# A change to a kernel

A Trainium2 kernel in raw Bass. Each change is traced through the code before it is run; then its result is given, and at the end why.

## The inputs

From the reference program:

~~~python
D_MODEL = 1024
BATCH = 1
SEQ = 256
DEPTH = 2
DEC_BATCH = 8
DEC_SEQ = 4
PAST_LEN = 256
PAGE_SIZE = 128
HEAD_DIM = 64
H_A = 8
H_B = 8
MIX_W_EVEN = (H_A + H_B) * HEAD_DIM
DIL_PATTERNS = ((128, 1), (512, 4), (2048, 16))
WINDOW_MAX = 2048
DIL_Q_BLOCK = 64
SB_Q_BLOCK = 128
SB_BIAS_INIT = -6.0
H_C = 4
DK_C = 128
DV_C = 128
H_D = 16
P_D = 64
N_D = 64
G_D = 4
D_INNER_D = H_D * P_D
CONV_W = 4
CONV_DIM = D_INNER_D + 2 * G_D * N_D
MIX_W_ODD = H_C * DV_C + D_INNER_D
IN_W_ODD = 2 * H_C * DK_C + 2 * H_C * DV_C + D_INNER_D + CONV_DIM + H_D
CHUNK = 64
D_FF = 2816
N_EXPERTS = 8
TOP_K = 2
D_FF_E = 3584
N_EVEN = (DEPTH + 1) // 2
N_ODD = DEPTH // 2
EPS = 1e-6
kernel_name = 'hybrid_dilated_stickbreak_hgrn2_mamba2_step'
~~~

The reference program's inputs, by name, type and shape:

~~~text
x_prompt: float32 [1, 256, 1024]
x_sample: float32 [8, 4, 1024]
cache_win_k: float32 [8, 1, 256, 8, 64]
cache_win_v: float32 [8, 1, 256, 8, 64]
cache_sb_k: float32 [20, 1, 128, 8, 64]
cache_sb_v: float32 [20, 1, 128, 8, 64]
page_table: int32 [8, 2]
state_hgrn: float32 [8, 1, 4, 128, 128]
state_ssm: float32 [8, 1, 16, 64, 64]
state_conv: float32 [8, 1, 3, 1536]
norm_mix_even: float32 [1, 1024]
w_in_even: float32 [1, 1024, 3072]
w_out_even: float32 [1, 1024, 1024]
sb_bias: float32 [1, 8]
norm_ffn_even: float32 [1, 1024]
w1_ffn: float32 [1, 1024, 2816]
w3_ffn: float32 [1, 1024, 2816]
w2_ffn: float32 [1, 2816, 1024]
norm_mix_odd: float32 [1, 1024]
w_in_odd: float32 [1, 1024, 4624]
hgrn_lb_logits: float32 [2, 512]
hgrn_gain: float32 [1, 512]
conv_w: float32 [1, 4, 1536]
conv_b: float32 [1, 1536]
dt_bias: float32 [1, 16]
a_log: float32 [1, 16]
d_skip: float32 [1, 16]
ssm_gain: float32 [1, 1024]
w_out_odd: float32 [1, 1536, 1024]
norm_ffn_odd: float32 [1, 1024]
w_router: float32 [1, 1024, 8]
we1: float32 [1, 8, 1024, 3584]
we3: float32 [1, 8, 1024, 3584]
we2: float32 [1, 8, 3584, 1024]
norm_final: float32 [1024]
~~~

## The kernel

This version passes the check below. Parts that the changes do not touch are left out, as marked.

~~~python
# ... lines 1 to 4 stand in the diff
F32 = mybir.dt.float32
F32R = mybir.dt.float32r
I32 = mybir.dt.int32
ALU = mybir.AluOpType
ACT = mybir.ActivationFunctionType
AX = mybir.AxisListType.X
P = 128
D = 1024
DC = D // P
TP = 256
NB, NT = 8, 4
TS = NB * NT
T = TP + TS
TILES = ((0, P), (P, P), (TP, TS))
# ... lines 19 to 26 left out
HM = 16
NE = 8
FE = 3584
FEC = FE // P
EPS = 1e-6
# ... lines 32 to 35 left out
CAP = 96
GROUP = 32
# ... lines 38 to 44 left out
FIRST_DOWNS = 4
DOWN_SLOTS = 7
IN_ODD_BLOCKS = (6, 7, 8, 9, 1, 0, 3, 4, 5, 2)
DIL_PATTERNS = ((128, 1), (512, 4), (2048, 16))
VEC = {"norm_mix_even": 0, "norm_ffn_even": 8, "norm_mix_odd": 16, "norm_ffn_odd": 24, "norm_final": 32,
# ... lines 50 to 66 left out
    within = p % GROUP - GROUP
# ... lines 68 to 96 left out
    core = {k: np.asarray(v, np.float32) for k, v in c.items()}
# ... lines 98 to 131 left out
    at, out = 0, {}
# ... lines 133 to 136 left out
class Count:
    def __init__(self, sem):
        self.sem, self.total, self.base = sem, 0, 0
    def up(self, by=1):
        self.total += by
        return self.sem, by
    def at(self, n):
        assert self.base + n > 0
        return self.sem, self.base + n
    def all(self):
        return self.sem, self.total
class Kernel:
    def __init__(self, nc, ctx, ins, outs, core, attn):
        self.nc, self.ins, self.outs = nc, ins, outs
        self.ctx = ctx
# ... lines 152 to 154 left out
        self.ps = ctx.enter_context(nc.psum_tensor("ps", [P, 8, 512], F32))
        self.residual = self.sb(ctx, "residual", [P, DC, T])
        self.act = self.sb(ctx, "act", [P, DC, T])
        self.core = self.sb(ctx, "core", [P, self.core_n])
# ... lines 159 to 162 left out
    def sb(self, ctx, name, shape, dt=F32, **side):
        return ctx.enter_context(self.nc.sbuf_tensor(name, shape, dt, **side))
# ... lines 165 to 175 left out
    def count(self, name):
# ... lines 177 to 186 stand in the diff
    def const(self, name):
        a, b = self.core_at[name]
        return self.core[:, a:b]
# ... lines 190 to 192 left out
    def weight_blocks(self):
        i = self.ins
        cols = lambda w, a, n: (w[0].rearrange("(k p) n -> p k n", p=P)[:, :, a:a + n], "cols", n)
        rows = lambda w, a, n: (w[0].rearrange("(k p) n -> p k n", p=P)[:, a:a + n, :], "rows", n)
# ... lines 197 to 211 left out
    def stream(self, sp, upto):
        for n in range(self.issued, min(upto, len(self.blocks))):
            src, how, width = self.blocks[n]
# ... lines 215 to 218 left out
            if how == "pair":
                for w, name in enumerate(("w1_ffn", "w3_ffn")):
                    part = self.ins[name][0].rearrange("(k p) n -> p k n", p=P)[:, :, 256 * src:256 * src + 256]
# ... lines 222 to 229 left out
    def __init__(self, k, gain, parts, rstd, lead=0):
        self.k, self.parts, self.rstd, self.first, self.lead = k, parts, rstd, VEC[gain], lead
        self.rounded, self.rest = k.count("x_rounded"), k.count("x_rest")
        self.squared, self.folded, self.summed = k.count("squared"), k.count("sq"), k.count("sum")
        self.mean, self.root = k.count("mean"), k.count("root")
# ... lines 235 to 245 left out
    def square(self, act):
        for n in range(2):
            at = slice(4 * n, 4 * n + 4)
            act.activation(self.k.act[:, at, :], self.k.residual[:, at, :], ACT.Square).then_inc(*self.squared.up())
# ... lines 250 to 302 left out
        at = slice(2 * n, 2 * n + 2)
# ... lines 304 to 309 left out
class GroupNorm:
    def __init__(self, k, x, rs):
        self.k, self.x, self.rs, self.scaled = k, x, rs, k.count("out")
        self.root = k.count("root")
    def roots(self, act, banks):
        for n, bank in enumerate(banks):
            act.activation(self.rs[:, 2 + n, :], self.k.ps[:, bank, 0:T], ACT.Ln, scale=1.0 / 256, bias=EPS).then_inc(*self.root.up())
        for n in range(2):
            act.wait_ge(*self.root.at(n + 1))
            act.activation(self.rs[:, 2 + n, :], self.rs[:, 2 + n, :], ACT.Exp, scale=-0.5).then_inc(*self.root.up())
    def scale(self, dve, j):
        y = self.x[:, j, :]
        if j == 4:
            dve.wait_ge(*self.root.at(4))
        dve.scalar_tensor_tensor(y, y, self.k.vec[:, 52 + j:53 + j], self.rs[:, j // 2, :], ALU.mult, ALU.mult).then_inc(*self.scaled.up())
class Split:
# ... lines 326 to 336 left out
        for h, (n, _, _, _) in enumerate(self.halves):
# ... lines 338 to 352 left out
    def round_hi(self, act, h):
        if h >= len(self.halves):
            return
        n, first, raw, _ = self.halves[h]
# ... lines 357 to 367 left out
    def products(self, pe, out, h, cols, rows, x, first, last, source=None, lo_at=None):
# ... lines 369 to 381 left out
class RouterHead:
    def __init__(self, k, work, early_up):
        self.k, self.early_up = k, early_up
        flat = k.act[:, :, :].rearrange("p c t -> p (c t)")
        self.rows = [flat[:, 0:D], flat[:, D:2 * D]]
        self.wr = flat[:, 2 * D:2 * D + 64].rearrange("p (c e) -> p c e", c=DC)
        self.lg = flat[:, 2 * D + 64:2 * D + 88].rearrange("p (i e) -> p i e", i=3)
        self.chosen = flat[:, 2 * D + 88:2 * D + 112].rearrange("p (i e) -> p i e", i=3)
# ... lines 390 to 397 stand in the diff
        self.wr_in, self.weighted, self.scored, self.turned, self.added, self.step = (k.count(n) for n in (
            "late_in", "weighted", "scored", "turned", "residual_added", "dve_step"))
    def turned_at(self, i, u):
        return self.k.ps[0:TILES[i][1], 1 + 3 * u + i, :]
    def load(self, sp):
        k = self.k
        sp.dma_start(self.wr, k.ins["w_router"][0].rearrange("(c p) e -> p c e", p=P)).then_inc(*self.wr_in.up(16))
        sp.dma_start(self.gain, k.ins["norm_ffn_odd"][0].unsqueeze(0).broadcast_to([P, D])).then_inc(*self.gains_in.up(16))
        sp.dma_start(self.last_gain, k.ins["norm_final"].unsqueeze(0).broadcast_to([P, D])).then_inc(*self.gains_in.up(16))
        for q in range(4):
            src = k.ins["norm_ffn_odd"][0].rearrange("(c q r) -> q c r", q=4, r=GROUP)[q:q + 1]
            sp.dma_start(self.gain_of_quarter[GROUP * q:GROUP * q + GROUP, :].rearrange("p (c r) -> p c r", c=DC), src.broadcast_to([GROUP, DC, GROUP]))\
# ... lines 410 to 420 stand in the diff
        k = self.k
# ... lines 422 to 432 stand in the diff
        for i, (a, n) in enumerate(TILES):
# ... lines 434 to 443 stand in the diff
            self.turn(pe, 0)
            self.turn(pe, 1)
# ... lines 446 to 472 stand in the diff
        def then(ins):
# ... lines 474 to 482 stand in the diff
        then(dve.tensor_tensor(eq[:, :, :, :], other, mine, ALU.is_equal))
        earlier = k.const("earlier_expert").rearrange("p (e f) -> p e f", e=NE).unsqueeze(1).broadcast_to([P, 3, NE, NE])
        then(dve.tensor_tensor(eq[:, :, :, :], eq[:, :, :, :], earlier, ALU.mult))
# ... lines 486 to 493 stand in the diff
    last = len(halves) - 1
    with ExitStack() as s:
# ... lines 496 to 498 left out
        piece = lambda buf, p: buf[:, :, D // PIECES * p:D // PIECES * p + D // PIECES]
        if source:
# ... lines 501 to 507 stand in the diff
                if source:
                    source.store_states(sp)
# ... lines 510 to 515 stand in the diff
                    if h or not norm:
                        sp_.await_hi(pe, h)
                    for m in range(DC):
# ... lines 519 to 525 left out
                        if hidden and h == 0 and m == 2 * ((total - 1) % 4):
                            pe.wait_ge(*hidden.scaled.at(2))
                        if hidden and h == last and m == 0:
                            pe.wait_ge(*hidden.rest.at(1))
# ... lines 530 to 536 left out
            def _(act):
                for h in range(len(halves)):
                    if source and h >= source.made:
                        act.wait_ge(*source.room)
                        act.wait_ge(*norm.scaled.at(2 * (h - source.made) + 2))
                        source.round_pair(act, h)
                    if norm and h == 0:
                        norm.roots(act, source.sum_banks)
                        for p in range(EARLY_PIECES, PIECES):
                            act.copy(piece(sp_.view(sp_.hi, 0), p), piece(halves[0][2], p)).then_inc(*sp_.hi_done.up())
                    elif h >= sp_.made:
                        sp_.round_hi(act, h)
                    if hidden and h == 1:
# ... lines 550 to 557 stand in the diff
                        act.wait_ge(*added.at(m + 1))
                        late.round_chunk(act, m, k.residual[:, m, :])
            @block.vector
            def _(dve):
# ... lines 562 to 582 left out
                for m in range(DC):
                    dve.wait_ge(*half_done.at(last + m + 1))
                    dve.tensor_tensor(k.residual[:, m, :], k.residual[:, m, :], k.ps[:, m, 0:T],
# ... lines 586 to 594 stand in the diff
    return eng.copy(out, in_) if eng.engine == mybir.EngineType.Activation else eng.tensor_copy(out, in_)
def stage_load_qkv(k, qkv, keys, bias, bias8, pages):
# ... lines 597 to 601 left out
    with ExitStack() as s:
        tok = k.sb(s, "tok", [P, 3, D])
        rows = k.sb(s, "rows", [P, P])
        parts = parts_of(k, s, "_qkv", DC)
        rstd = k.sb(s, "rstd_qkv", [P, T])
        const_in, vec_in, x_in, x_late, second_in = (k.count(n) for n in ("const_in", "vec_in", "x_in", "rows_in", "late_in"))
        turned, copied, vec_ready = k.count("turned"), k.count("copied"), k.count("first_ready")
# ... lines 609 to 611 left out
        norm = LateNorm(k, "norm_mix_even", parts, rstd)
        with k.stage() as block:
            sp_.start()
            @block.sync
            def _(sp):
                prompt = ins["x_prompt"][0].rearrange("(t p) d -> p t d", p=P)
                first = ins["w_in_even"][0].rearrange("(k p) n -> p k n", p=P)
# ... lines 619 to 636 left out
                def turn(c):
                    if c >= 6:
                        pe.wait_ge(*copied.at(c - 5))
                        pe.wait_ge(*norm.rest.at(c - 5))
                    for i, (a, n) in enumerate(TILES):
                        mm = pe.transpose(k.ps[:, bank_of(c), a:a + n], tok[0:n, i, P * c:P * c + P], ident[0:n, 0:n])
                    mm.then_inc(*turned.up())
# ... lines 644 to 711 left out
                def keep(c):
                    dve.wait_ge(*norm.rounded.at(c + 1))
                    dve.tensor_copy(k.residual[:, c, :], k.ps[:, bank_of(c), 0:T]).then_inc(*copied.up())
# ... lines 715 to 742 left out
def stage_attention(k, qkv, v_tokens, k_tokens, keys, soft0, prob, x, own, bias, bias8, pages):
# ... lines 744 to 746 left out
    W_S = PAST + TS
# ... lines 748 to 764 left out
        scored, taken, z_ready, exped, shifted, weighed, turned, copied, mixed, out = (k.count(n) for n in (
            "scored", "scores_taken", "z_ready", "exped", "shifted", "weighed", "turned", "copied", "mixed", "mixed_out"))
        copied_late, scaled, summed = k.count("copied_odd"), k.count("scaled"), k.count("summed")
        placed, keys_turned, scored_s, z_ready_s, exped_s, shifted_s, weighed_s, turned_s, copied_s, mixed_s, masked_s, collected_s, out_s = (k.count(n) for n in (
            "placed", "keys_turned", "scored_s", "z_ready_s", "exped_s", "shifted_s", "weighed_s", "turned_s", "copied_s", "mixed_s",
            "masked_s", "collected_s", "out_s"))
        keys_copied = (k.count("keys_copied_act"), k.count("keys_copied_dve"))
        keys_in = [k.count(f"keys_in{b}") for b in range(4)]
        vals_in, pages_in, bias_in, biased, zeroed = (k.count(n) for n in ("vals_in", "pages_in", "bias_in", "row_bias", "zeroed"))
        act_step, dve_step, v_stored = k.count("act_step"), k.count("dve_step"), k.count("stored")
# ... lines 775 to 845 left out
                def turn(i):
                    if i == 0:
                        pe.wait_ge(*weighed.at(1))
                        for eng in range(2):
                            pe.wait_ge(*kv_copied[eng].at(6))
                    if i >= 1:
                        pe.wait_ge(*copied.at(i))
                    if i >= 3:
                        pe.wait_ge(*copied_late.at(sum(steps[n][1] for n in range(i))))
                    if i >= 1:
                        pe.wait_ge(*weighed.at(i + 1))
                    for kt in range(steps[i][1] + 1):
                        for j in range(4):
                            mm = pe.transpose(k.ps[:, 2 + kt, P * j:P * j + P], prob[:, i % 2, j, P * kt:P * kt + P], ident)
                    mm.then_inc(*turned.up())
# ... lines 861 to 999 left out
                def then(ins, sig=dve_step):
                    ins.then_inc(*sig.up())
                    dve.wait_ge(*sig.all())
# ... lines 1003 to 1184 left out
                def then(ins, sig=act_step):
                    ins.then_inc(*sig.up())
                    act.wait_ge(*sig.all())
# ... lines 1188 to 1336 left out
    done, added = k.count("product_done"), k.count("residual_added")
# ... lines 1338 to 1377 left out
    norm.lead = -LAST
class Hidden:
    def __init__(self, k, s, parts, norm):
        self.k, self.parts, self.norm = k, parts, norm
        self.pair = [k.sb(s, f"hidden_pair{n}", [P, 2, T]) for n in range(2)]
        self.done, self.scaled, self.gated, self.made = (k.count(n) for n in ("pair_done", "scaled", "gated", "hidden_made"))
        self.rounded, self.rest, self.before = k.count("rounded"), k.count("rest"), 0
# ... lines 1385 to 1403 left out
    def take(self, dve, m):
        dve.wait_ge(*self.rounded.at(self.nth(m)))
        dve.tensor_tensor(self.parts[1][:, m, :], self.pair[m % 2][:, 1, :], self.parts[0][:, m, :].bitcast(F32), ALU.subtract)\
           .then_inc(*self.rest.up())
def stage_ffn_up(k, norm, weights, hidden):
    first, SUM = 8, 7
# ... lines 1410 to 1470 left out
    hidden.before = FC - 1
Q, F_, V, G, Z, X, DT = 0, 4, 8, 12, 16, 24, 36
# ... lines 1473 to 1476 left out
    first = 25
    done, out = k.count("product_done"), (k.count("even_out"), k.count("odd_out"))
    dt_block, halves, x, rstd, SUM, HELD = IN_ODD_BLOCKS.index(9), in_odd_halves(k), norm.parts, norm.rstd, 6, -norm.lead
# ... lines 1480 to 1485 left out
    lb_max, lb_exp, sigmoids, scaled = (k.count(n) for n in ("lb_max", "lb_exp", "sigmoids", "scaled"))
    old, decay, last = dta["old"], dta["decay"], dta["last"]
    par_in, raw_ready, log_ready, a_ready, dt_done, sums, ended, diffed = (k.count("d_" + n) for n in (
        "par_in", "raw", "log", "a", "dt", "sums", "ended", "diff"))
    act_step, dve_step = k.count("act_step"), k.count("dve_step")
    acum, wend = dta["acum"], dta["wend"]
    f, keep = proj[:, F_:F_ + 4, :], hg["k"]
# ... lines 1493 to 1573 left out
                def then(ins):
                    ins.then_inc(*act_step.up())
                    act.wait_ge(*act_step.all())
# ... lines 1577 to 1633 left out
                def then(ins, sig=dve_step):
                    ins.then_inc(*sig.up())
                    dve.wait_ge(*sig.all())
# ... lines 1637 to 1730 left out
def stage_hgrn(k, proj, hg, mixed_out, dt, dta, par):
    q, v, gate = proj[:, Q:Q + 4, :], proj[:, V:V + 4, :], proj[:, G:G + 4, :]
    k0, q0, decay = hg["k"], hg["q"], dta["decay"]
    dtt, at_s, last = dta["tok"], dta["tok_s"], dta["last"]
# ... lines 1735 to 1738 left out
    dve_step = k.count("dve_step")
    with ExitStack() as s:
# ... lines 1741 to 1788 left out
        SIDE, SUM = (6, 7, 4, 2, 6, 7, 6, 7), (3, 5, 4)
# ... lines 1790 to 1822 left out
                def then(ins, sig=dve_step):
                    ins.then_inc(*sig.up())
                    dve.wait_ge(*sig.all())
# ... lines 1826 to 1911 left out
                def square(n):
                    dst = (prompt_of(sq)[:, 0:512], prompt_of(sq)[:, 512:1024], sample_of(sq))[n]
                    act.wait_ge(*n_["y_dot"].at(n + 1))
                    act.activation(dst, k.ps[:, n, 0:dst.shape[1]], ACT.Square, scale=P ** -0.5).then_inc(*n_["sq"].up())
# ... lines 1916 to 2139 left out
    rows = dta["rows_dram"].ap()[4 * n:4 * n + 4, :].unsqueeze(0).broadcast_to([P, 4, TP])
# ... lines 2141 to 2143 left out
    dtt, at_s, rows, rows_s, ebc = (dta[x] for x in ("tok", "tok_s", "rows", "rows_s", "ebc"))
    first_out = 4
    dve_step = k.count("dve_step")
# ... lines 2147 to 2338 left out
                def then(ins, sig=dve_step):
                    ins.then_inc(*sig.up())
                    dve.wait_ge(*sig.all())
                def score(j):
                    m = dec[j % 4]
                    dve.wait_ge(*n_["exp"].at(j + 1))
                    dve.tensor_tensor(m[:, :, :], m[:, :, :], gm[:, j // 2, :].unsqueeze(1).broadcast_to([P, 2, 384]), ALU.mult)\
                       .then_inc(*n_["scores"].up())
                def take(j):
                    y = mixed_out[:, first_out + j, 0:TP]
                    dve.wait_ge(*n_["y_dot"].at(j + 1))
                    dve.tensor_tensor(y, k.ps[:, 5 + j % 2, 0:TP], proj[:, Z + j, 0:TP], ALU.mult).then_inc(*n_["y_taken"].up())
# ... lines 2351 to 2371 left out
                dve.tensor_tensor(by_skip[:, :, :], k.const("ident").unsqueeze(1).broadcast_to([P, 8, P]),
                                  dta["skip"][:, :].unsqueeze(2).broadcast_to([P, 8, P]), ALU.mult).then_inc(*skip_made.up())
# ... lines 2374 to 2438 left out
                dve.tensor_tensor(mixed_out[:, first_out:first_out + 8, TP:T], ys[:, :, :], proj[:, Z:Z + 8, TP:T], ALU.mult).then_inc(*n_["scaled"].up())
# ... lines 2440 to 2469 left out
                def square(j):
                    act.wait_ge(*n_["y_taken"].at(j + 1))
                    act.activation(dta["sq"][:, j, 0:TP], mixed_out[:, first_out + j, 0:TP], ACT.Square).then_inc(*n_["sq"].up())
# ... lines 2473 to 2526 left out
        source.made, source.room = 2, dta["statep_stored"]
        source.sum_banks = SUM_BANKS[2:]
# ... lines 2529 to 2535 left out
def load_up(k, sp, moe, e, b):
    n, which, c = b // 16, ("we1", "we3")[b // 8 % 2], b % 8
    sp.dma_start(moe["up_ring"][:, c, :], up_block(k, e, n, which, c)).then_inc(k.count(f"up_loaded{c}").sem, 16)
def load_down(k, sp, moe, e, r):
    at = r % DOWN_SLOTS
    dst = moe["down_ring"][:, at, :].rearrange("p (a d) -> p a d", a=2)
    sp.dma_start(dst, down_block(k, e, r)).then_inc(k.count(f"down_loaded{at}").sem, 16)
def gather(k, pool, moe, at):
    xn = moe["xn_dram"].ap().rearrange("t (q n) -> (t q) n", q=4)
# ... lines 2545 to 2551 stand in the diff
    I = ITEMS
    raw, table, pick = (moe[x] for x in ("raw", "table", "pick"))
    lg, chosen, sums = head.lg, head.chosen, head.sums
    with ExitStack() as s:
# ... lines 2556 to 2560 left out
        stat = k.sb(s, "row_stat", [P, 3, 2])
        tok = k.sb(s, "xn_tokens", [P, 3, D])
        rows = [head.rows[0], head.rows[1], tail[:, :]]
        first = [tok[0:n, i, :] for i, (_, n) in enumerate(TILES)]
        slots = k.sb(s, "slots", [P, CAP])
        at_first = k.sb(s, "at_first", [P, 3, CAP])
        rstd = k.sb(s, "rstd_tokens", [P, 3])
# ... lines 2568 to 2594 left out
            "down_used", "xg_ready", "pick_ready", "item_gathered", "y_copied", "y_stored"))
        up_loaded = [k.count(f"up_loaded{c}").sem for c in range(UP_SLOTS)]
# ... lines 2597 to 2607 stand in the diff
            n = TILES[i][1]
# ... lines 2609 to 2615 stand in the diff
                def free_up(i, b):
                    sp.wait_ge(up_used, i * UP + (b - UP_SLOTS + 2))
# ... lines 2618 to 2627 left out
                def starts_of_next(i, e, blocks):
                    for b in blocks:
                        free_up(i, UP + b)
                        load_up(k, sp, moe, e, b)
                def expert(i):
# ... lines 2633 to 2642 stand in the diff
                sp.wait_ge(*tabled.at(1))
# ... lines 2644 to 2647 left out
                last = n_before_last(sp)
# ... lines 2649 to 2671 left out
            def _(pool):
# ... lines 2673 to 2678 left out
                last = n_before_last(pool)
                with pool.Fori(0, last) as i:
                    turn, taken = pool.compute_val(i + 1), pool.compute_val(i + 2)
# ... lines 2682 to 2695 left out
            def _(pe):
                def open_item():
                    pe.wait_ge(silu_done, 1)
                    for g in range(3):
# ... lines 2700 to 2704 left out
                        for c in range(2):
                            pe.wait_ge(up_loaded[c], 16)
                            block_of = head.early_up[:, UP_COLS * c:UP_COLS * c + UP_COLS].rearrange("p (q n) -> p q n", q=4)
                            for q in range(4):
                                mm = pe.matmul(k.ps[32 * q:32 * q + 32, g, 0:FW], xg[:, c, g, :], block_of[:, q, :],
                                               start=c == 0, stop=False, skip_group_check=True)
                            if g == 2:
# ... lines 2712 to 2718 stand in the diff
                        open_item()
# ... lines 2720 to 2750 left out
                def find():
# ... lines 2752 to 2756 left out
                    mm.then_inc(*found.up())
# ... lines 2758 to 2762 left out
                def combine():
                    pe.wait_ge(*own_made.at(6))
                    pe.wait_ge(y_copied, last + 1)
                    pe.wait_ge(item_taken, last + 2)
                    for i, (a, n) in enumerate(TILES):
                        if i == 2:
                            pe.wait_ge(*added.at(7))
                        for g in range(3):
                            for q in range(4):
# ... lines 2772 to 2788 stand in the diff
                            mm = pe.matmul(out, at_first[0:n, i, GROUP * g:GROUP * g + GROUP], by_quarter[:, q, :, :],
                                           start=i == 0, stop=i == 2, skip_group_check=True)
                    mm.then_inc(*found.up())
# ... lines 2792 to 2795 left out
                last = n_before_last(pe)
# ... lines 2797 to 2801 left out
            def _(dve):
# ... lines 2803 to 2806 left out
                def then(ins, sig=dve_step):
                    ins.then_inc(*sig.up())
# ... lines 2809 to 2824 stand in the diff
                    ins = dve.transpose(xg[:, :, g, :], raw[:, g, :].rearrange("p (j r) -> p j r", r=GROUP))
                    if g < 2:
                        ins.then_inc(*half_x.up())
                    else:
                        dve.wait_ge(*half_x.at(3))
# ... lines 2830 to 2836 stand in the diff
                then(dve.scalar_tensor_tensor(rank[:, :, :], cum[:, 0:NE].unsqueeze(1).broadcast_to([P, 3, NE]), float(CAP), rank[:, :, :], ALU.mult, ALU.add))
                dve.scalar_tensor_tensor(spot[:, 0, :, :], rank[:, :, :], -FAR, chosen[:, :, :], ALU.add, ALU.mult).then_inc(*dve_step.up())
                then(dve.scalar_tensor_tensor(spot[:, 1, :, :], rank[:, :, :], 1.0, chosen[:, :, :], ALU.add, ALU.mult))
                dve.tensor_reduce(home[:, 0, :], spot[:, 0, :, :], AX, ALU.min).then_inc(*dve_step.up())
# ... lines 2841 to 2846 left out
                dve.tensor_tensor(at_slot[:, :, :, :], n_past[:, :, :].unsqueeze(3).broadcast_to([P, 2, 3, P]), slot, ALU.is_equal)\
                   .then_inc(*dve_step.up())
# ... lines 2849 to 2905 left out
                last = n_before_last(dve)
# ... lines 2907 to 2912 left out
                for j, (_, n) in enumerate(TILES):
                    if j == 0:
                        dve.wait_ge(*vals_in.at(48))
                    dve.scalar_tensor_tensor(rows[j], first[j], moe["gate"][0:n, 0, j:j + 1], rows[j], ALU.mult, ALU.add)\
                       .then_inc(*added.up())
                dve.wait_ge(*added.at(3))
                dve.wait_ge(*rows_in.at(48))
                for j, (_, n) in enumerate(TILES):
                    dve.scalar_tensor_tensor(rows[j], second[j], moe["gate"][0:n, 1, j:j + 1], rows[j], ALU.mult, ALU.add)\
                       .then_inc(*added.up())
                dve.wait_ge(*added.at(6))
                def add_last(j):
                    n = TILES[j][1]
                    by_quarter = rows[j].rearrange("p (q n) -> p q n", q=4)
                    dve.wait_ge(*combined.at(j + 1))
                    dve.tensor_tensor(by_quarter, k.ps[0:n, 4 * (j % 2):4 * (j % 2) + 4, 0:256], by_quarter, ALU.add).then_inc(*added.up())
                def mean(j):
                    n = TILES[j][1]
                    dve.wait_ge(*squared.at(j + 1))
                    dve.tensor_scalar(stat[0:n, j, 0:1], stat[0:n, j, 0:1], 1.0 / D, EPS, ALU.mult, ALU.add).then_inc(*ready.up())
                def scale(j):
                    n = TILES[j][1]
                    dve.wait_ge(*rooted.at(2 * j + 2))
# ... lines 2936 to 2944 left out
                scale(1)
# ... lines 2946 to 2958 stand in the diff
                    act.wait_ge(*xn_made.at(4 * i + 4))
                    act.dma_start(moe["xn_dram"].ap()[a:a + n, :], tok[0:n, i, :]).then_inc(*stored.up(16))
# ... lines 2961 to 2969 left out
                def copy_y(i):
                    act.wait_ge(down_used, i * DOWN + (DOWN + DOWN_SLOTS))
                    act.copy(y[:, 0:2, :], k.ps[:, 6, :].rearrange("p (g d) -> p g d", g=2)).then_inc(y_copied, 1)
                    act.copy(y[:, 2, :], k.ps[:, 7, 0:256]).then_inc(item_taken, 1)
                last = n_before_last(act)
# ... lines 2975 to 2981 left out
                def square(j):
                    n = TILES[j][1]
                    act.wait_ge(*added.at(6 + j + 1))
                    act.activation(first[j], rows[j], ACT.Square, accum_out=stat[0:n, j, 0:1]).then_inc(*squared.up())
# ... lines 2986 to 2997 left out
def program(nc, ins, outs, core, attn):
    with ExitStack() as ctx:
        k = Kernel(nc, ctx, ins, outs, core, attn)
        with ExitStack() as early:
# ... lines 3002 to 3039 left out
            with ExitStack() as s:
# ... lines 3041 to 3047 left out
                dta = {"acum": acum, "wend": wend, "tok": k.sb(s, "dt_tokens", [P, 2, 48]),
                       "skip": k.sb(s, "skip", [P, 8]), "sq": k.act, "tok_s": k.sb(s, "dt_samples", [P, 3, 2, 2]), "rows_in": [],
                       "rows_dram": nc.dram_tensor("decay_rows", [HM, TP], F32), "rows_s_dram": nc.dram_tensor("decay_rows_s", [HM, TS], F32)}
# ... lines 3051 to 3058 left out
                dta["rows"] = k.sb(s, "decay_rows_all", [P, 2, 4, TP])
# ... lines 3060 to 3066 left out
                mixed_out = k.sb(s, "mixed_out", [P, 12, T])
                stage_hgrn(k, proj, hg, mixed_out, dt, dta, par)
                turned.close()
                with ExitStack() as c:
                    parts = parts_of(k, c, "_hgrn_out", 4)
                    source = SplitInput(k, mixed_out, 12, *([p] for p in parts))
                    with ExitStack() as t:
                        weights = weight_parts(k, t, "_out_odd")
                    source.first_hi = weights[0][0][:, :].rearrange("p (a b) -> p a b", a=2)
# ... lines 3076 to 3089 stand in the diff
        'hgrn_gain', 'conv_w', 'conv_b', 'dt_bias', 'a_log', 'd_skip', 'ssm_gain', 'w_out_odd',
        'norm_ffn_odd', 'w_router', 'we1', 'we3', 'we2', 'norm_final']
# ... lines 3092 to 3094 left out
def kernel(**inputs):
# ... lines 3096 to 3100 left out
    core, attn = shape_constants()
# ... lines 3102 to 3109 left out
    for i, shape in enumerate(_OUTS):
        outs.append(nc.dram_tensor(f"out_{i}_dram", shape, F32, kind="ExternalOutput").ap())
# ... lines 3112 to 3114 left out
~~~

## The check

Each version is built for the chip and then run in the instruction-level simulator with its race detector on. The run must end, and the outputs must be finite and agree with the reference within bounds. A version can fail by a data race, a semaphore race, a deadlock, NaN or inf, wrong values, a read of memory that it has not written, or a refusal by the build. The simulator fills memory that was never written with NaN and refuses most reads of bytes that still belong to an earlier tile.

## Change 1, to the kernel above

~~~diff
--- before.py
+++ after.py
@@ -1,4 +1,4 @@
-from contextlib import ExitStack
+from contextlib import ExitStack, nullcontext
 import concourse.bass as bass
 import numpy as np
 from concourse import mybir
@@ -177,10 +177,10 @@
         if name not in self.counts:
             self.counts[name] = Count(self.ctx.enter_context(self.nc.semaphore(name)))
         return self.counts[name]
-    def stage(self, **how):
+    def stage(self, within=None):
         for c in self.counts.values():
             c.base = c.total
-        return self.nc.Block(**how)
+        return nullcontext(within) if within else self.nc.Block()
     def warm(self, pe, bank, times):
         for _ in range(times):
             pe.matmul(self.ps[:, bank, 0:T], self.const("ident"), self.ones_wide[:, :], start=True, stop=True)
@@ -390,8 +390,10 @@
         self.sums = flat[:, 2 * D + 112:2 * D + 118].rearrange("p (u i) -> p u i", u=2)
         self.gt, self.eq = (work[:, 192 * n:192 * n + 192].rearrange("p (i e f) -> p i e f", i=3, e=NE) for n in range(2))
         self.junk = [work[:, n:n + 512] for n in (512, 1024, 1536)]
-        self.squared, self.kept = k.count("squared"), k.count("copied")
-        self.gain, self.gains_in = k.const("head_pair"), k.count("x_in")
+        self.turned_here = []
+        self.part = work[0:NE, 0:T]
+        self.squared, self.gain, self.gains_in = k.count("squared"), k.const("head_pair"), k.count("x_in")
+        self.part_scored, self.part_kept, self.kept, self.chose = (k.count(x) for x in ("scored_s", "copied_s", "keys_copied_dve", "weighed_s"))
         at = k.core_at["ssd_past"][0]
         self.last_gain = k.core[:, at:at + D]
         self.gain_of_quarter = k.core[:, at + D:at + D + 256]
@@ -410,11 +412,12 @@
               .then_inc(*self.gains_in.up(16))
         for c in range(EARLY_UP):
             sp.dma_start(self.early_up[:, UP_COLS * c:UP_COLS * c + UP_COLS], up_block(k, slice(0, 1), 0, "we1", c)).then_inc(k.count(f"up_loaded{c}").sem, 16)
-        sp.wait_ge(*self.gains_in.at(96))
+        self.gains_here = self.gains_in.at(96)
     def weigh(self, dve):
         gain = self.k.vec[:, VEC["norm_ffn_odd"]:VEC["norm_ffn_odd"] + DC].unsqueeze(2).broadcast_to([P, DC, NE])
         dve.memset(self.sums, 0.0).then_inc(*self.step.up())
         dve.memset(self.lg, 0.0).then_inc(*self.step.up())
+        self.sums_clear = self.step.all()
         dve.wait_ge(*self.wr_in.at(16))
         dve.tensor_tensor(self.wr, self.wr, gain, ALU.mult).then_inc(*self.weighted.up())
     def score(self, pe, c):
@@ -422,11 +425,20 @@
         if c == 0:
             pe.wait_ge(*self.weighted.at(1))
         pe.wait_ge(*self.added.at(c + 1))
+        mm = pe.matmul(k.ps[0:NE, 0, 0:T], self.wr[:, c, :], k.residual[:, c, :], start=c == 0, stop=c == DC - 2)
+        if c == DC - 2:
+            mm.then_inc(*self.part_scored.up())
+            self.part_here = self.part_scored.all()
+    def finish_scores(self, pe):
+        k = self.k
+        pe.wait_ge(*self.part_kept.at(1))
+        pe.wait_ge(*self.added.at(DC))
         for i, (a, n) in enumerate(TILES):
-            mm = pe.matmul(k.ps[0:n, 0, NE * i:NE * i + NE], k.residual[:, c, a:a + n], self.wr[:, c, :],
-                           start=c == 0 and i == 0, stop=c == DC - 1, skip_group_check=True)
-        if c == DC - 1:
-            mm.then_inc(*self.scored.up())
+            out = k.ps[0:n, 0, T + NE * i:T + NE * i + NE]
+            pe.matmul(out, self.part[:, a:a + n], k.const("ident")[0:NE, 0:NE], start=i == 0, stop=False, skip_group_check=True)
+            mm = pe.matmul(out, k.residual[:, DC - 1, a:a + n], self.wr[:, DC - 1, :], start=False, stop=True, skip_group_check=True)
+        mm.then_inc(*self.scored.up())
+        self.scores_here = self.scored.all()
     def turn(self, pe, c):
         k = self.k
         pe.wait_ge(*self.added.at(max(c, 3 if c < 4 else 6) + 1))
@@ -434,10 +446,13 @@
             mm = pe.transpose(self.turned_at(i, c // 4)[:, P * (c % 4):P * (c % 4) + P], k.residual[:, c, a:a + n], k.const("ident"))
         if c % 4 == 3:
             mm.then_inc(*self.turned.up())
+            self.turned_here.append(self.turned.all())
     def follow(self, pe, m):
-        if m == 4:
+        if m == 2:
             self.score(pe, 0)
+        elif m == 3:
             self.score(pe, 1)
+        elif m == 4:
             self.score(pe, 2)
         elif m == 5:
             self.score(pe, 3)
@@ -446,27 +461,30 @@
         elif m == 6:
             self.score(pe, 4)
             self.turn(pe, 2)
+            self.turn(pe, 3)
+        elif m == 7:
             self.score(pe, 5)
-        elif m == 7:
-            self.turn(pe, 3)
             self.score(pe, 6)
-            self.score(pe, 7)
-            for c in range(4, DC):
+            for c in range(4, DC - 1):
                 self.turn(pe, c)
-            self.k.warm(pe, 7, 2)
-    def take(self, act):
-        act.wait_ge(*self.step.at(1))
-        for nth, (i, u) in enumerate(((2, 0), (0, 0), (1, 0), (0, 1), (1, 1), (2, 1))):
-            n = TILES[i][1]
-            act.wait_ge(*self.turned.at(u + 1))
-            if u == 0 and i < 2:
-                act.wait_ge(*self.kept.at(i + 1))
-            if nth >= 3:
-                act.wait_ge(*self.squared.at(nth - 2))
-            act.activation(self.junk[nth % 3][0:n, :], self.turned_at(i, u), ACT.Square, accum_out=self.sums[0:n, u, i:i + 1]).then_inc(*self.squared.up())
+            self.finish_scores(pe)
+            self.turn(pe, DC - 1)
+            self.k.warm(pe, 7, 5)
+    def square(self, act, u):
+        if u == 0:
+            act.wait_ge(*self.sums_clear)
+        for i, (_, n) in enumerate(TILES):
+            act.wait_ge(*self.turned_here[u])
+            if u:
+                act.wait_ge(*self.squared.at(i + 1))
+            act.activation(self.junk[i][0:n, :], self.turned_at(i, u), ACT.Square, accum_out=self.sums[0:n, u, i:i + 1]).then_inc(*self.squared.up())
+    def keep_part(self, dve):
+        dve.wait_ge(*self.part_here)
+        dve.tensor_copy(self.part, self.k.ps[0:NE, 0, 0:T]).then_inc(*self.part_kept.up())
     def keep(self, dve):
-        dve.wait_ge(*self.turned.at(1))
+        dve.wait_ge(*self.turned_here[0])
         for i in range(2):
+            dve.wait_ge(*self.squared.at(i + 1))
             dve.tensor_copy(self.rows[i][:, 0:512], self.turned_at(i, 0)).then_inc(*self.kept.up())
     def choose(self, dve):
         k, lg, gt, eq, chosen = self.k, self.lg, self.gt, self.eq, self.chosen
@@ -474,9 +492,9 @@
             ins.then_inc(*self.step.up())
             dve.wait_ge(*self.step.all())
         dve.wait_ge(*self.step.all())
-        dve.wait_ge(*self.scored.at(1))
-        dve.tensor_copy(lg[0:TS, 2, :], k.ps[0:TS, 0, 16:24]).then_inc(*self.step.up())
-        then(dve.tensor_copy(lg[:, 0:2, :], k.ps[:, 0, 0:16].rearrange("p (i e) -> p i e", i=2)))
+        dve.wait_ge(*self.scores_here)
+        dve.tensor_copy(lg[0:TS, 2, :], k.ps[0:TS, 0, T + 16:T + 24]).then_inc(*self.step.up())
+        then(dve.tensor_copy(lg[:, 0:2, :], k.ps[:, 0, T:T + 16].rearrange("p (i e) -> p i e", i=2)))
         other = lg[:, :, :].unsqueeze(2).broadcast_to([P, 3, NE, NE])
         mine = lg[:, :, :].unsqueeze(3).broadcast_to([P, 3, NE, NE])
         dve.tensor_tensor(gt[:, :, :, :], other, mine, ALU.is_gt).then_inc(*self.step.up())
@@ -486,8 +504,8 @@
         then(dve.tensor_tensor(gt[:, :, :, :], gt[:, :, :, :], eq[:, :, :, :], ALU.add))
         then(dve.tensor_reduce(chosen[:, :, :], gt[:, :, :, :], AX, ALU.add))
         valid = k.const("valid").rearrange("p (i e) -> p i e", i=3)
-        then(dve.scalar_tensor_tensor(chosen[:, :, :], chosen[:, :, :], 2.0, valid, ALU.is_lt, ALU.mult))
-def gemm_rows(k, tag, first, total, x, source=None, norm=None, head=None, weights=None, hidden=None, late=None):
+        dve.scalar_tensor_tensor(chosen[:, :, :], chosen[:, :, :], 2.0, valid, ALU.is_lt, ALU.mult).then_inc(*self.chose.up())
+def gemm_rows(k, tag, first, total, x, source=None, norm=None, head=None, weights=None, hidden=None, late=None, within=None):
     half_done, added = k.count("row_half_done"), k.count("residual_added")
     nblocks, PIECES = -(-total // 4), 4
     halves = row_halves(k, first, total)
@@ -501,7 +519,7 @@
             for part, rest_of_x in zip(source.parts, parts_of(k, s, tag, total - 2 * source.made)):
                 part.bufs.append(rest_of_x)
             x = source.parts
-        with k.stage() as block:
+        with k.stage(within) as block:
             sp_.start()
             @block.sync
             def _(sp):
@@ -510,6 +528,7 @@
                 k.stream(sp, first + nblocks + EARLY_SLOTS)
                 if head:
                     head.load(sp)
+                    head.all_read = half_done.at(last + DC)
             @block.tensor
             def _(pe):
                 for h in range(len(halves)):
@@ -550,8 +569,6 @@
                         hidden.gate(act, total - 1)
                         hidden.round(act, total - 1)
                         act.preload_act_table_set(LOG_EXP)
-                if head:
-                    head.take(act)
                 if late:
                     sp_.round_hi(act, last + 1)
                     for m in range(in_time):
@@ -586,9 +603,6 @@
                                       ALU.add).then_inc(*added.up())
                     if late and 1 <= m <= in_time:
                         late.take_chunk(dve, m - 1, k.residual[:, m - 1, :])
-                if head:
-                    head.keep(dve)
-                    head.choose(dve)
         if late:
             late.lead = -in_time
 def copy(eng, out, in_):
@@ -2545,7 +2559,7 @@
     for g in range(3):
         pool.indirect_dma_start(moe["raw"][:, g, :], None, xn, bass.IndirectOffsetOnAxis(at[:, g:g + 1], 0))\
             .then_inc(k.count("item_gathered").sem, 16)
-def stage_experts(k, moe, head):
+def stage_experts(k, moe, head, within):
     UP, DOWN = 32, 14
     JN = UP_COLS // P
     FW = UP_COLS // 4
@@ -2597,11 +2611,11 @@
         down_loaded = [k.count(f"down_loaded{c}").sem for c in range(DOWN_SLOTS)]
         vals_in, rows_in, added, squared, ready, rooted, done, stored = (k.count(x) for x in (
             "vals_in", "rows_in", "residual_added", "squared", "mean", "root", "normed", "stored"))
-        summed, copied, averaged, inverted, exp_in, exped, ranked, counted, slotted, found = (k.count(x) for x in (
-            "summed", "copied", "scaled", "weighed", "diff", "exped", "ranked", "past_placed", "slotted", "found"))
+        copied, averaged, inverted, exp_in, exped, ranked, counted, slotted, found = (k.count(x) for x in (
+            "copied", "scaled", "weighed", "diff", "exped", "ranked", "past_placed", "slotted", "found"))
         half_x, tabled, xn_made, dve_step = (k.count(x) for x in ("placed", "taps", "tokens_copied", "dve_step"))
         cleared, zeros_in, diagonal, spread, own_made, combined = (k.count(x) for x in (
-            "zeroed", "kv_stored", "turned_s", "mixed_s", "masked_s", "mixed"))
+            "zeroed", "keys_in0", "turned_s", "mixed_s", "masked_s", "mixed"))
         def n_before_last(eng):
             return eng.value_load(table[0:1, ITEMS + 1:ITEMS + 2], min_val=NE - 1, max_val=MAX_ITEMS - 1)
         def homes_of(i):
@@ -2609,7 +2623,8 @@
             at = k.ps[:, 6, 256 * i:256 * i + 256] if i < 2 else k.ps[:, 7, 512 - 2 * TS:512]
             return at.rearrange("p (u t) -> p u t", u=2)
         both_of = k.ps[:, 6, :].rearrange("p (i u t) -> p u i t", i=2, u=2)
-        with k.stage() as block:
+        ranks = k.ps[:, 7, T:T + 24].rearrange("p (i e) -> p i e", i=3)
+        with k.stage(within) as block:
             xn_in = stored.at(48)
             @block.sync
             def _(sp):
@@ -2633,10 +2648,13 @@
                     return bass.ds(sp.value_load(table[0:1, bass.ds(i, 1)], min_val=0, max_val=NE - 1), 1)
                 late = range(DOWN_SLOTS, DOWN)
                 e = slice(0, 1)
+                sp.wait_ge(*head.all_read)
+                for r in range(FIRST_DOWNS):
+                    load_down(k, sp, moe, e, r)
+                sp.wait_ge(*head.chose.at(1))
+                sp.wait_ge(*head.squared.at(6))
                 for b in range(EARLY_UP, UP_SLOTS):
                     load_up(k, sp, moe, e, b)
-                for r in range(FIRST_DOWNS):
-                    load_down(k, sp, moe, e, r)
                 ups(0, e, range(UP_SLOTS, UP))
                 for r in range(FIRST_DOWNS, DOWN_SLOTS):
                     load_down(k, sp, moe, e, r)
@@ -2712,7 +2730,7 @@
                                 mm.then_inc(up_used, 1)
                 def count():
                     for i in range(3):
-                        mm = pe.matmul(k.ps[:, 7, 32:32 + NE], k.const("ones"), chosen[:, i, :], start=i == 0, stop=i == 2)
+                        mm = pe.matmul(k.ps[:, 7, T + 32:T + 32 + NE], k.const("ones"), chosen[:, i, :], start=i == 0, stop=i == 2)
                     mm.then_inc(*counted.up())
                 def item(i, opening=False):
                     if opening:
@@ -2772,17 +2790,16 @@
                                 mm = pe.matmul(k.ps[0:n, 4 * (i % 2) + q, 0:256], own[32 * q:32 * q + 32, g, a:a + n], y[32 * q:32 * q + 32, g, :],
                                                start=g == 0, stop=g == 2)
                         mm.then_inc(*combined.up())
-                for i in range(3):
-                    for e in range(i + 1):
-                        mm = pe.matmul(k.ps[:, 1, NE * i:NE * i + NE], k.const("ones") if e < i else k.const("before"), chosen[:, e, :],
-                                       start=e == 0, stop=e == i)
-                mm.then_inc(*ranked.up())
-                k.warm(pe, 2, 2)
+                pe.wait_ge(*head.chose.at(1))
+                pe.matmul(ranks[:, :, :], k.const("before"), chosen[:, :, :], start=True, stop=False, skip_group_check=True)
+                pe.matmul(ranks[:, 1:3, :], k.const("ones"), chosen[:, 0:1, :].broadcast_to([P, 2, NE]), start=False, stop=False, skip_group_check=True)
+                pe.matmul(ranks[:, 2, :], k.const("ones"), chosen[:, 1, :], start=False, stop=True, skip_group_check=True).then_inc(*ranked.up())
+                k.warm(pe, 1, 2)
                 pe.wait_ge(*slotted.at(3))
                 for g in range(3):
                     for i, (_, n) in enumerate(TILES):
-                        if g == 0 and i != 1:
-                            pe.wait_ge(*copied.at(3 + i // 2))
+                        if g == 0:
+                            pe.wait_ge(*(head.kept.at(3), copied.at(2), copied.at(3))[i])
                         by_quarter = rows[i][0:n, :].rearrange("p (c q r) -> p q c r", c=DC, q=4)
                         for q in range(4):
                             out = k.ps[32 * q:32 * q + 32, (0, 2, 3)[g], 0:256].rearrange("p (c r) -> p c r", c=DC)
@@ -2809,16 +2826,22 @@
                     dve.wait_ge(*sig.all())
                 dve.memset(cum[:, 0:1], 0.0).then_inc(*dve_step.up())
                 ones = k.ones_wide[:, 0:CAP]
-                then(dve.tensor_tensor_scan(slots[:, :], ones, ones, 0.0, ALU.mult, ALU.add))
+                dve.tensor_tensor_scan(slots[:, :], ones, ones, 0.0, ALU.mult, ALU.add).then_inc(*dve_step.up())
+                head.keep_part(dve)
+                head.keep(dve)
+                head.choose(dve)
+                dve.wait_ge(*head.squared.at(6))
                 then(dve.tensor_tensor(rstd[:, :], sums[:, 0, :], sums[:, 1, :], ALU.add))
-                then(dve.tensor_scalar(rstd[:, :], rstd[:, :], 1.0 / D, EPS, ALU.mult, ALU.add), averaged)
+                dve.tensor_scalar(rstd[:, :], rstd[:, :], 1.0 / D, EPS, ALU.mult, ALU.add).then_inc(*averaged.up())
+                dve.wait_ge(*head.turned_here[1])
+                dve.tensor_copy(rows[0][:, 512:D], head.turned_at(0, 1)).then_inc(*head.kept.up())
                 dve.wait_ge(*ranked.at(1))
-                ranks = k.ps[:, 1, 0:24].rearrange("p (i e) -> p i e", i=3)
                 then(dve.scalar_tensor_tensor(spot0[:, :], ranks[:, :, 0], 1.0, chosen[:, :, 0], ALU.add, ALU.mult))
                 dve.wait_ge(*inverted.at(2))
                 for i in range(3):
                     dve.tensor_scalar(at_first[:, i, :], slots[:, :], spot0[:, i:i + 1], rstd[:, i:i + 1], ALU.is_equal, ALU.mult)                       .then_inc(*slotted.up())
                 dve.tensor_copy(rank[:, :, :], ranks).then_inc(*half_x.up())
+                dve.wait_ge(*head.gains_here)
                 for g in range(3):
                     dve.wait_ge(*found.at(g + 1))
                     then(dve.tensor_tensor(raw[:, g, :], k.ps[:, (0, 2, 3)[g], 0:256], head.gain_of_quarter, ALU.mult))
@@ -2830,7 +2853,7 @@
                         ins.then_inc(xg_ready, 1)
                 dve.memset(y[:, :, :], 0.0).then_inc(*cleared.up())
                 dve.wait_ge(*counted.at(1))
-                count = k.ps[:, 7, 32:32 + NE]
+                count = k.ps[:, 7, T + 32:T + 32 + NE]
                 then(dve.tensor_scalar(cnt[:, :], count, float(CAP), 1.0, ALU.is_gt, ALU.add))
                 then(dve.scalar_tensor_tensor(cnt[:, :], count, 2.0 * CAP, cnt[:, :], ALU.is_gt, ALU.add))
                 then(dve.tensor_tensor_scan(cum[:, 1:NE + 1], k.ones_wide[:, 0:NE], cnt[:, :], 0.0, ALU.mult, ALU.add))
@@ -2946,13 +2969,15 @@
                 scale(2)
             @block.scalar
             def _(act):
+                head.square(act, 0)
                 act.copy(tail[:, 0:512], head.turned_at(2, 0)).then_inc(*copied.up())
+                head.square(act, 1)
+                act.copy(rows[1][:, 512:D], head.turned_at(1, 1)).then_inc(*copied.up())
                 act.wait_ge(*averaged.at(1))
                 act.activation(rstd[:, :], rstd[:, :], ACT.Ln).then_inc(*inverted.up())
                 act.wait_ge(*inverted.at(1))
                 act.activation(rstd[:, :], rstd[:, :], ACT.Exp, scale=-0.5).then_inc(*inverted.up())
-                for i in range(3):
-                    act.copy(rows[i][:, 512:D], head.turned_at(i, 1)).then_inc(*copied.up())
+                act.copy(rows[2][:, 512:D], head.turned_at(2, 1)).then_inc(*copied.up())
                 act.wait_ge(*exp_in.at(1))
                 act.activation(gate[:, :, :], gate[:, :, :], ACT.Exp).then_inc(*exped.up())
                 for i, (a, n) in enumerate(TILES):
@@ -3076,14 +3101,15 @@
                     stage_ssd(k, proj, xc, dta, mixed_out, source)
                     k.sb(c, "room_for_weights", [P, 2 * SLOT])
                     head = RouterHead(k, dta["rows"][:, :, :, :].rearrange("p a b t -> p (a b t)"), flat)
-                    gemm_rows(k, "_out_odd", 35, 12, None, source, GroupNorm(k, mixed_out[:, 4:12, :], k.act[:, 0:4, :]), head, weights)
+                    last_block = ctx.enter_context(k.stage())
+                    gemm_rows(k, "_out_odd", 35, 12, None, source, GroupNorm(k, mixed_out[:, 4:12, :], k.act[:, 0:4, :]), head, weights, within=last_block)
         with ExitStack() as s:
             moe = {"raw": k.sb(s, "item_raw", [P, 3, 256]),
                    "pick": k.sb(s, "item_pick", [P, GROUPS], I32),
                    "pick_now": k.sb(s, "item_pick_now", [P, 3], I32), "home": k.sb(s, "item_home", [P, GROUPS], I32), "home_now": k.sb(s, "item_home_now", [P, 3], I32),
                    "gate": k.sb(s, "token_gate", [P, 2, 3]), "table": k.sb(s, "item_table", [1, ITEMS + 2], I32),
                    "xn_dram": nc.dram_tensor("xn_rows", [T, D], F32), "y_dram": nc.dram_tensor("y_rows", [2 * T + CAP, D], F32)}
-            stage_experts(k, moe, head)
+            stage_experts(k, moe, head, last_block)
 _INS = ['x_prompt', 'x_sample', 'cache_win_k', 'cache_win_v', 'cache_sb_k', 'cache_sb_v', 'page_table',
         'state_hgrn', 'state_ssm', 'state_conv', 'norm_mix_even', 'w_in_even', 'w_out_even', 'sb_bias',
         'norm_ffn_even', 'w1_ffn', 'w3_ffn', 'w2_ffn', 'norm_mix_odd', 'w_in_odd', 'hgrn_lb_logits',
~~~

### Trace

1. The hunks in order.
- Import: `nullcontext`.
- `stage(within)`: rebases counts, then either reuses a given Block or opens a new one.
- `RouterHead.__init__`: adds `part` in `work[0:8, 0:288]`; counts `scored_s`, `copied_s`, `keys_copied_dve`, `weighed_s`.
- `load`: the SP wait for 96 becomes `gains_here`. `weigh`: keeps `sums_clear`.
- `score`/`finish_scores`: bank 0, partitions 0-7, columns 0:288, then columns 288:312.
- `turn`, `follow`: recorded turn counts and a new schedule.
- `take` becomes `square`; `keep_part` is new; `keep` waits for squares; `choose` signals `chose`.
- `gemm_rows`: `within`, `all_read`; head calls on ACT and DVE removed.
- `stage_experts`: semaphore renames, `ranks` and `count` in bank 7, SP loads under new waits, head work on DVE and ACT.
- `program`: one `last_block` for both stages.

2. Do counter values survive the merge? `stage` runs `c.base = c.total` before returning the nullcontext. `residual_added` gains 8 in the first half, so experts' `added.at(3)` means base+3 past those 8. Several values that cross over are stored as absolute pairs: `scores_here`, `part_here`, `turned_here`, `sums_clear`, `gains_here`, `all_read`. Those attributes are set by the first half's tracing, which precedes the second's. The two halves do not share a stale base.

3. Scores. For c=0..6, `lhsT = wr[:, c, :]` is [128,8] and the residual is [128,288], giving [8,288] in bank 0; `start=c == 0`, `stop` at 6. Bank 0 held product m=0; `pe.wait_ge(*self.added.at(c + 1))` covers the DVE read of it. `finish_scores`: `part[:, a:a+n]` [8,n] against an 8×8 identity gives [n,8], then chunk 7 is added. Only i=0 has `start`, with 128 partitions, so bits over the whole bank clear; i=1 and i=2 write other columns, where the first write overwrites and the second adds, as the Trainium skill's PSUM page states. `part_kept` orders this after the DVE read of bank 0. The sum is the old eight-chunk sum.

4. Could `score(0)` at m=2 deadlock on `weighted`? The DVE loop over m is printed contiguously with no `weigh` in it, and its adds need only product m. `weigh` therefore lies in the left-out lines before the loop. At m=7, `finish_scores` waits `added.at(8)`, as the old `score(7)` did. `part_kept` comes from DVE after its eighth add, then the memset and scan, then `part_here` from score(6), which PE issues earlier. No cycle.

5. Transposes. u=0 fills banks 1-3 after `added.at(4)`, u=1 banks 4-6 after `added.at(7)` and turn(7) after 8. These cover the DVE reads of products 1-3 and 4-6. `warm` on bank 7 follows the wait for 8.

6. ACT against DVE in one bank. `square(act, 0)` reads banks 1, 2, 3; `keep` reads bank 1 after `squared.at(1)` and bank 2 after `squared.at(2)`, while ACT goes on to bank 3. `square(act, 1)` reads 4, 5, 6; DVE copies bank 4 only after `head.squared.at(6)`. ACT then copies 5 and 6. No two engines meet. `junk[i]` is reused for u=1 behind `squared.at(i + 1)`; `sums` is cleared before `sums_clear`.

7. `choose` writes `gt`/`eq` in work columns 0:384, over `part`. PE reads `part` in `finish_scores`, and `scores_here` is waited for first. `chosen` is read by PE after `chose`, and by DVE after `ranked`.

8. Ranks. Matmul one puts before·c_i in all three groups (24 columns); two adds ones·c0 to groups 1 and 2 through a zero-step broadcast; three adds ones·c1 to group 2. That equals the removed loop. `warm(pe, 1, 2)` overwrites bank 1 after `chose`, which follows `keep` and, through its wait, the square of bank 1.

9. Does `count` in bank 7 collide with DVE reading `ranks` there? `slotted.at(3)` precedes `rank` being copied, so that wait alone is too weak. The copy increments `half_x`, and DVE waits `half_x.at(3)` (the copy plus two transposes) in the g=2 branch, though only after issuing that branch's transpose. The exact place where `count` is called is left out. The `at_first` matmuls go to banks 0, 2 and 3. `homes_of(2)` uses columns 448:512 of bank 7 and overlaps neither `ranks` (288:312) nor `count` (320:328).

10. Operands of the `at_first` matmuls: i=0 waits `kept.at(3)` (two `keep` copies plus the second half of rows[0]); i=1 waits `copied.at(2)`; i=2 `copied.at(3)`. ACT order is tail first half, rows[1], rows[2], so 1, 2, 3 match. Bank 0 was read before `chose`; bank 2 likewise; bank 3 by the tail copy, copied 1. All are covered.

11. Does removing the barrier let new tiles overwrite live ones? DVE's first writes, `cum` and `slots`, follow its own eighth add, which waited for the last product, so weights and parts are no longer read. SP's down loads wait `all_read`; up loads wait `chose` and `squared.at(6)`, which end every use of `gt`, `eq`, `part` and `junk`. `work` belongs to `dta["rows"]`, whose scope has closed by then, so a new tile at those addresses could be hit. The allocation lines are left out; the up-load waits fit a layout with the up ring there. No printed line shows `slots` or `cum` there.

12. Gains: DVE waits `gains_here` (16+16+64=96) before `gain_of_quarter`. The store behind `dta["statep_stored"]` is closed by `act.wait_ge(*source.room)` ahead of rounding. The rename `kv_stored` to `keys_in0` gives the zeros DMA a count of its own in this block.

13. Is re-entering one Block's engine functions legal, with semaphores made after it exiting first? No printed line forbids it; the builder's behaviour is not shown.

14. Nothing printed fails. The riskiest access is the use of `work` after its scope; for the up ring, `sp.wait_ge(*head.chose.at(1))` and `sp.wait_ge(*head.squared.at(6))` close it. The remaining doubt is the placement of small tiles in freed space, which would first show as a data race. The forecast is a pass.

Verdict before the run: it passes the check (chance of passing: 66 in 100).

### Result

The version failed with a data race.

~~~text
RaceCondition: Single-core race (core 0)
WRITE(row_stat) without proper synchronization with prior op WRITE(row_stat) which is DVE instruction #783, but this WRITE is only synchronized with DVE instructions through #781.
Prior Instruction I-15604 : DVE TensorScalarPtr wait:S[squared]>=7 out=[dt.float32@row_stat_set:[[6, 128], [1, 1]]] in=[dt.float32@row_stat_set:[[6, 128], [1, 1]], 0.0009765625, 0.000001] op0=AluOpType.mult reverse0=False op1=AluOpType.add reverse1=False apply_transpose=False is_tensor_scalar_addr=False is_scalar_tensor_tensor=False is_tensor_tensor_scan=False negate_second_output=False  update:S[mean]++1
Current Instruction I-15726 : ACT Activation wait:S[residual_added]>=31 out=[dt.float32@xn_tokens_set:[[3072, 128], [1, 1024]], dt.float32@row_stat_set:[[6, 128], [1, 1]]] in=[dt.float32@act_set:[[2304, 128], [1, 1024]], 0, 1, 0] func=ActivationFunctionType.Square  update:S[squared]++1
~~~

## Trying a fix

The message names two unordered writes to column 0 of `row_stat`: prior, DVE's `mean(0)` scaling, waiting `squared`>=7; current, ACT's final `square(0)`, waiting `residual_added`>=31 and synchronized with DVE only through #781. `mean(j)` should wait for that square. Its `squared.at(1)` is 7, so the base is 6. `head.squared` is the same `Count`. The change moved head's six squares from the previous stage into this one without a new rebase, so they raise the semaphore from 6 to 12, and the final squares to 13, 14 and 15. Thus `mean(0)`, `mean(1)` and `mean(2)`, waiting for 7, 8 and 9, pass on head's squares. The repair must skip six. Shifting the one wait in `mean` mends all three calls; head's own `at(1)` to `at(6)` waits already count its squares correctly.

~~~diff
--- before.py
+++ after.py
@@ -2952,5 +2952,5 @@
                 def mean(j):
                     n = TILES[j][1]
-                    dve.wait_ge(*squared.at(j + 1))
+                    dve.wait_ge(*squared.at(6 + j + 1))
                     dve.tensor_scalar(stat[0:n, j, 0:1], stat[0:n, j, 0:1], 1.0 / D, EPS, ALU.mult, ALU.add).then_inc(*ready.up())
                 def scale(j):
~~~

`mean(j)` now waits for 13, 14 or 15, raised only by final `square(j)`, so each statistic is complete before DVE scales it. All squares are on ACT and in order, so a later increment follows the counted ones. `square(j)` itself waits only for `added.at(6 + j + 1)`; one way to a deadlock would be a DVE order in which `mean(j)` precedes `add_last(j)`, which is unlikely. A left-out wait on another shared count remains the chief risk, but the fault appeared late in the kernel. Chance of passing: 90 in 100.

The patched version passed the check.

The run confirms the count: with `mean` waiting past the head's six squares, the race is gone and the whole check passes (the patched version was not run on a chip). It cures the fault, since `mean(j)` now waits for the Square that fills its column. It adds no order beyond that and gives up nothing of the change. The forecast's remark about the order of `mean(j)` and `add_last(j)` guesses at left-out lines.

## Why change 1 failed

The rule comes from the code: `at(n)` counts every increment of that name since `c.base = c.total`, whoever makes it. Before the change, `head.take(act)` made its increments inside `gemm_rows`, and the next `stage` call folded them into the base, so `squared.at(j + 1)` meant the last norm's squares alone.

The code settles that a chip can be harmed (not run): the wait is already met, so `mean` can scale a `stat` that does not yet hold the sum.

The trace in hindsight. Step 2 went wrong. It asked whether counter values survive the merge and listed values stored absolutely, closing with "The two halves do not share a stale base." It checked `residual_added`, but not whether increments moved past the rebase disturb later `at` waits on the same name. No step visited `mean` or `row_stat` in the final norm.

The printed code showed it: `self.squared` is `k.count("squared")`, the list in `stage_experts` contains `"squared"`, the three activations of each `head.square` call do `.then_inc(*self.squared.up())`, and `dve.wait_ge(*squared.at(j + 1))` was left unchanged. The edit itself gave `kept` a new name, away from `"copied"`, which pointed to this hazard.

Step 6 used `head.squared.at(6)` correctly. Step 14's "Nothing printed fails." is false, since `mean`'s wait is printed, and it named the wrong riskiest place; its doubt about small tiles concerns code that the patched version leaves unchanged.

To carry over. When increments move across the point where a named counter is rebased, list every user of that name after it and recount each wait: a relative wait such as `squared.at(j + 1)` can otherwise be met early by the moved increments.
